# A change to a kernel

A Trainium2 kernel in raw Bass. Each change is traced through the code before it is run; then its result is given, and at the end why.

## The inputs

From the reference program:

~~~python
D_MODEL = 1024
BATCH = 1
SEQ = 256
DEPTH = 1
MOBA_HEADS = 8
HEAD_DIM = 64
MOBA_WIDTH = MOBA_HEADS * HEAD_DIM
MOBA_BLOCK = 256
MOBA_TOPK = 3
MOBA_Q_CHUNK = 32
ROPE_THETA = 500000.0
ROPE_DIM = HEAD_DIM // 4
RWKV_HEADS = 8
RWKV_WIDTH = RWKV_HEADS * HEAD_DIM
RWKV_DECAY_LORA = 64
RWKV_AAA_LORA = 64
RWKV_GATE_LORA = 128
RWKV_SHIFT_WIDTH = 3 * RWKV_WIDTH + RWKV_DECAY_LORA + RWKV_AAA_LORA + RWKV_GATE_LORA
GN_EPS = 64e-5
IN_SIZES = (MOBA_WIDTH, MOBA_WIDTH, MOBA_WIDTH, RWKV_SHIFT_WIDTH, 2 * D_MODEL)
IN_WIDTH = sum(IN_SIZES)
PEER_HEADS = 8
PEER_NKEYS = 128
PEER_EXPERTS = PEER_NKEYS * PEER_NKEYS
PEER_QDIM = 256
PEER_HALF = PEER_QDIM // 2
PEER_TOPK = 16
PEER_CHUNK = 128
RMS_EPS = 1e-6
NEG_INF = -1e30
DEPTH_2 = 2
N_A = DEPTH_2 // 2
N_B = DEPTH_2 - N_A
H_A = 4
DK_A = D_MODEL // H_A
DV_A = 2 * DK_A
WIDTH_A = H_A * DV_A
CHUNK = 128
ROPE_BASE_A = 10000.0
H_B = 16
QK_NOPE = 128
QK_ROPE = 64
V_HEAD = 128
Q_LORA = 768
KV_LORA = 512
Q_BLOCK = 128
def setup_inputs(seed=0):
    out = dict(first_inputs(seed))
    for name, value in second_inputs(seed + 1).items():
        if name != "x":
            out[name + "_2"] = value
    return out
def setup_inputs(seed=0):
    import zlib
    import numpy as np
    out = dict(_drawn_inputs(seed))
    spreads = {}
    factors = {'b_ada': 3.608,
     'norm1_g': 5.059,
     'q_norm_g': 8.0,
     'k_norm_g': 8.0,
     'rwkv_w2': 6.539,
     'rwkv_k_k': 7.695,
     'rwkv_k_a': 4.041,
     'rwkv_ln_g': 8.0,
     'rwkv_ln_b': 32.715,
     'norm2_g': 3.908,
     'b_q_norm_2': 8.0,
     'kv_norm_2': 8.0}
    for name, (base, spread) in spreads.items():
        noise = np.random.default_rng([zlib.crc32(name.encode()), seed]).standard_normal(out[name].shape)
        drawn = base * np.exp(spread * noise) if base else spread * noise
        out[name] = __import__('jax').numpy.asarray(drawn.astype(out[name].dtype))
    for name, factor in factors.items():
        out[name] = (out[name] * factor).astype(out[name].dtype)
    return out
~~~

## The kernel

This version passes the check below. Parts that the changes do not touch are left out, as marked.

~~~python
import concourse.bass as bass
from concourse import mybir
from concourse.alu_op_type import AluOpType as ALU
from contextlib import ExitStack
import numpy as np
F32 = mybir.dt.float32
F32R = mybir.dt.float32r
I32 = mybir.dt.int32
U32 = mybir.dt.uint32
ACT = mybir.ActivationFunctionType
AX = mybir.AxisListType
P = 128
T = 256
NEG = -1e30
PI = float(np.pi)
C1 = {}
# ... lines 17 to 23 stand in the diff
C1A = C1["ident"][0]
C2 = {"cosA": (0, 256), "sinA": (256, 256), "cosB": (512, 256), "sinB": (768, 256), "dec": (1024, 1536)}
C2W = 2560
VEC = {}
# ... lines 28 to 43 left out
KRV = (2, 3, 0, 1, 4, 5)
# ... lines 45 to 65 left out
    for _ in range(4):
# ... lines 67 to 87 left out
CHUNKS = chunk_order()
LATER = CHUNKS.index(("a_qk", 0))
def chunk_size(c):
    kt, nf, _ = WEIGHTS[CHUNKS[c][0]]
# ... lines 92 to 111 left out
def chunk_rounds():
    n, rounds = [0] * MANY, []
    for c in range(len(CHUNKS)):
        s = chunk_slot(c)
        n[s] += 1
        rounds.append(n[s])
    return rounds
ROUND = chunk_rounds()
# ... lines 120 to 125 stand in the diff
    wait_ge = then_inc = dma_start = activation = matmul = transpose = tensor_tensor = tensor_scalar = step
    scalar_tensor_tensor = tensor_copy = reciprocal = reduce_max = reduce_sum = memset = step
    tensor_tensor_scan = max = max_index = match_replace = tensor_single_scalar = step
class Marks:
    def __init__(self, zero):
        self.at, self.bank, self.zero, self.dry = {}, {}, zero, True
    def on(self, name):
        if self.dry:
            return self.at.get(name, (self.zero, 1))
        return self.at[name]
class Lane:
    def __init__(self, q, sem, marks):
        self.q, self.sem, self.marks, self.n, self.met = q, sem, marks, 0, {}
    def wait_ge(self, sem, v):
        if v > self.met.get(sem.name, 0):
            self.met[sem.name] = v
            self.q.wait_ge(sem, v)
    def up(self, name=None):
        self.n += 1
        if name is not None:
            self.mark(name)
        return self.sem, 1
    def mark(self, name):
        self.marks.at[name] = (self.sem, self.n)
    def last(self):
        return self.sem, self.n
class Arena:
    def __init__(self, t, lo, hi):
        self.t, self.at, self.hi = t, lo, hi
    def take(self, n):
        o = self.at
        self.at += n
        assert self.at <= self.hi, (self.at, self.hi)
        return self.t[:, o:o + n]
    def tiles(self, k, n=T):
        return self.take(k * n).rearrange("p (k t) -> p k t", k=k)
def flat(x):
    return x.rearrange("p k t -> p (k t)")
def bc(ap, n):
    return ap.unsqueeze(1).broadcast_to([P, n, T])
def b4(b):
    return b.rearrange("p (q t) -> p q t", q=4)
# ... lines 168 to 171 left out
class Mem:
    def __init__(self, nc, ctx, D, out):
        def sbuf(name, shape, dt=F32):
# ... lines 175 to 185 left out
        self.pe_done, self.dve_done, self.act_done, self.pool_done = (
            sem(n) for n in ("pe_done", "dve_done", "act_done", "pool_done"))
# ... lines 188 to 195 left out
    def cst(self, name, lo=0, hi=None):
        o, w = C1[name]
        return self.con[:, o + lo:o + (w if hi is None else hi)]
    def vc(self, name, i=0, n=1):
        o, _ = VEC[name]
        return self.vec[:, o + i:o + i + n]
    def m4(self, name):
        return self.cst(name).unsqueeze(1).broadcast_to([P, 4, P])
    def tile(self, name):
        return self.ps[self.marks.bank.get(name, 0)][:, :]
# ... lines 206 to 211 left out
    def front(self):
        ar = self.ar
        A = Arena(ar, FEW * PIECE, ARENA)
        self.cA, self.sA, self.tS = A.take(T), A.take(T), A.take(256).rearrange("p (q i) -> p q i", q=4)
# ... lines 216 to 223 left out
        self.al, self.be, self.kd, self.rd, self.zv = (A.tiles(4) for _ in range(5))
        self.XN = ar[:, xn_at:xn_at + 2048].rearrange("p (k t) -> p k t", k=8)
        self.XM = ar[:, xn_at + 2048:xn_at + 4096].rearrange("p (k t) -> p k t", k=8)
        self.Vt = A.take(1024).rearrange("p (t f) -> p t f", t=2)
        prep_at = A.at
# ... lines 229 to 235 stand in the diff
        self.turned["v"] = flat(self.zv).rearrange("p (h f) -> p h f", h=2)
        self.U0 = R.take(1024).rearrange("p (h a k i) -> p h a k i", h=2, a=2, k=4)
        self.WT = R.take(1024).rearrange("p (k t) -> p k t", k=4)
# ... lines 239 to 241 left out
        self.Yy = L.take(1024).rearrange("p (k t) -> p k t", k=4)
        self.AK = [b4(L.take(512)), b4(R.take(512))]
        self.AR = [b4(A.take(512)) for _ in range(4)]
        places_at = self.extra_at = A.at
        self.places = [([b4(A.take(512)) for _ in range(8)], A.take(256).rearrange("p (q i) -> p q i", q=4))
                       for _ in range(2)]
# ... lines 248 to 254 stand in the diff
        self.squares = [Q.tiles(4), Q.tiles(4)]
        self.rot, self.k_root = self.squares
        self.c_sigmoid = flat(self.rot)
        self.sqH, self.rsH = ar[:, places_at:places_at + 2048].rearrange("p (k t) -> p k t", k=8), self.Ysq[:, 0, :]
# ... lines 259 to 268 left out
        at = PEER_BASE + 2 * third
        self.Qp = Arena(ar, at, ARENA).tiles(16)
        self.S = ar[:, at + 4096:at + 8192].rearrange("p (a g n) -> p a g n", a=2, g=16)
# ... lines 272 to 311 left out
        at = B.at
# ... lines 313 to 321 left out
class Feed:
    def __init__(self, split):
        self.split, self.issued, self.taken, self.ni, self.nt = split, 0, 0, 0, 0
    def take(self):
        while self.issued < len(CHUNKS) and self.ni - self.nt < NS and self.issued - self.taken < FEW:
            name, j = CHUNKS[self.issued]
            if name not in RAW:
                if self.split is not None:
                    self.split(self.ni, name, j)
                self.ni += 1
            self.issued += 1
        n = self.nt
        if CHUNKS[self.taken][0] not in RAW:
            self.nt += 1
# ... lines 336 to 342 stand in the diff
    s = n % NS * PIECE
    src, h, l = (x.rearrange("p (k f) -> p k f", k=kt)
                 for x in (m.chunk(c), m.WH[:, s:s + kt * nf * P], m.WL[:, s:s + kt * nf * P]))
    half = max(kt // 2, 1)
    return c, src, h, l, ((0, half), (half, kt))
def half_over(n, i):
    def size(x):
        kt, nf, _ = WEIGHTS[SPLIT[x][0]]
# ... lines 351 to 356 left out
        for _ in range(2 * nf - 1):
# ... lines 358 to 366 left out
        for _ in range(3):
# ... lines 368 to 380 left out
def some(steps, n=1):
    for _ in range(n):
        next(steps, None)
def finish(steps):
    for _ in steps:
        pass
def beside(main, side, ratio):
    due = 0.0
    for _ in main:
# ... lines 390 to 393 left out
def tensor_program(q, m):
    p = Lane(q, m.pe_done, m.marks)
    on, cst, small = m.marks.on, m.cst, m.small
    ident, ones, blk = cst("ident"), cst("ones"), cst("blk")
# ... lines 398 to 405 left out
        m.marks.bank[name] = b
        return m.ps[b][:, :]
    def bank(name, of=ring):
        b = of["ids"][of["at"] % len(of["ids"])]
        of["at"] = (of["at"] + 1) % len(of["ids"])
        return give(b, name)
    def mm(o, pairs, start=True, stop=True, skip=False):
        for i, (l, r) in enumerate(pairs):
            ins = q.matmul(o, l, r, start=start and i == 0, stop=stop and i == len(pairs) - 1, skip_group_check=skip)
        return ins
# ... lines 416 to 420 left out
    def take():
        n = feed.take()
        name, j = SPLIT[n]
        _, _, h, l, halves = split_views(m, n, name, j)
        return n, h, l, halves
    def proj_steps(name, k0, *need, js=None, of=ring, by=None):
        kt, nf, nch = WEIGHTS[name]
        for j in range(nch) if js is None else js:
# ... lines 429 to 431 left out
            tiles = [(name, j * nf + f) for f in range(0, nf, 2)]
            banks = []
            for i, (x, z) in enumerate(halves):
                p.wait_ge(*on(("lo", n, i)))
                if by is not None:
                    p.wait_ge(*on((by, "half", i)))
                for f in range(nf):
# ... lines 439 to 445 left out
                    if z == kt and (g == 1 or f == nf - 1):
                        ins.then_inc(*p.up(tiles[f // 2]))
# ... lines 448 to 454 left out
    def tok_steps(name, k0, *need, of=ring):
        kt, nf, nch = WEIGHTS[name]
        fw = nf * P
        for j in range(nch):
# ... lines 459 to 461 left out
            tiles = [(name, tt, j * fw) for tt in range(2)]
            banks = [bank(tile, of) for tile in tiles]
            for i, (x, z) in enumerate(halves):
                p.wait_ge(*on(("lo", n, i)))
                for tt in range(2):
                    ts = slice(tt * P, (tt + 1) * P)
                    mm3(banks[tt][:, 0:fw], [(RH[:, k0 + k, ts], RL[:, k0 + k, ts], h[:, k, :], l[:, k, :])
                                             for k in range(x, z)], start=i == 0, stop=z == kt).then_inc(*p.up(tiles[tt]))
# ... lines 470 to 474 left out
    def colsum(tile, x, nk, need):
        p.wait_ge(*on(need))
        mm(bank(tile)[:, 0:T], [(ones, x[:, k, :]) for k in range(nk)]).then_inc(*p.up(tile))
    def tile_sums(tag, f, last, sq, x=None):
# ... lines 479 to 481 left out
        p.wait_ge(*on((tag, "squared", f)))
        if x is not None:
            mm(b[:, 0:T], [(ones, x[:, f, :])], start=f == 0, stop=f == last, skip=True)
        ins = mm(b[:, T:2 * T], [(ones, sq[:, f, :])], start=f == 0 and x is None, stop=f == last, skip=True)
        if f == last:
            ins.then_inc(*p.up((tag, "sums")))
    def blksum(tag, src, need):
        s2 = flat(src)
        for f in range(2):
# ... lines 491 to 496 stand in the diff
        w = m.chunk(c).rearrange("p (k f) -> p k f", k=8)
        b = bank(("ada", j))
        p.wait_ge(*on("c wide"))
        p.wait_ge(*m.loaded(c))
        for k in range(8):
            s = slice(32 * (k % 4), 32 * (k % 4) + 32)
# ... lines 503 to 510 left out
    def attention(tag, heads, dv, parts, vof, base, pts, scs, need):
        def scores(h):
# ... lines 513 to 517 left out
            mm(b[:, 128:384], [(x[:, 128:256], k[:, 0:256]) for x, k in pr]).then_inc(*p.up((tag, "sc", h)))
# ... lines 519 to 524 left out
        def values(h):
# ... lines 526 to 529 left out
            mm(b[o:o + dv, 128:256], [(vof(h, 1), pts[h % 2][:, 256:384])], start=False).then_inc(*p.up((tag, "va", h)))
# ... lines 531 to 542 left out
    def turn(nm, src, need, of=ring):
        for h in range(2):
            b = bank(("turned", nm, h), of)
            p.wait_ge(*on(need))
# ... lines 547 to 549 left out
    def quads(tag, hf, ls, rs, *need):
        gs = (2 * hf, 2 * hf + 1)
        banks = [bank((tag, g)) for g in gs]
# ... lines 553 to 560 left out
    def halves_of(tag, hf, w, ls, rs, need):
        gs = (2 * hf, 2 * hf + 1)
        banks = [bank((tag, g)) for g in gs]
        for g in gs:
            p.wait_ge(*on(need(g)))
        for k in range(4):
            for i, g in enumerate(gs):
                lo = 64 * (g % 2)
# ... lines 569 to 571 left out
    def pair(hf):
        ts = slice(hf * P, hf * P + P)
# ... lines 574 to 580 left out
        def cols(x, g, k):
            lo = 64 * (g % 2)
# ... lines 583 to 634 left out
    def states():
        ST, U, WT = m.ST, m.U0, m.WT
        beT, kdT, vT = (m.turned[n] for n in ("be", "kd", "v"))
        for c in range(8):
# ... lines 639 to 651 left out
            for par in range(2):
                lo = 64 * par
# ... lines 654 to 660 left out
            if c < 7:
                p.wait_ge(*on(("out", ("ws", c, 1))))
                outer(bs, beT, lambda par, k, f: U[rb:rb + 32, hf, par, k, :], False).then_inc(*p.up(("state mm", c)))
            if c % 4 == 3:
                p.wait_ge(*on(("out", ("ws", c, 1))))
                gs = (2 * hf, 2 * hf + 1)
                banks = [bank(("y", g)) for g in gs]
                for g in gs:
                    p.wait_ge(*on(("out", ("ar", g))))
                for k in range(4):
                    for i, g in enumerate(gs):
                        lo = 64 * i
                        mm(banks[i][lo:lo + 64, k * P:(k + 1) * P], [(U[:, hf, i, k, :], m.AR[g][:, k, :])],
                           start=k == 0, stop=False, skip=True)
                for k in range(4):
                    for x in range(4):
                        for i, g in enumerate(gs):
                            lo = 64 * i
# ... lines 679 to 685 left out
    def q_sums():
        b = bank("q sums")
        p.wait_ge(*on(("qk squared", 0)))
# ... lines 689 to 692 left out
        ins.then_inc(*p.up("q sums"))
    def partners(f):
# ... lines 695 to 697 left out
            p.wait_ge(*on("k scaled"))
        mm(b, [(cst("rotA"), m.qk[:, f:f + 2, :])]).then_inc(*p.up(("rotA", f)))
    def y_sum(tag, hf, src, need):
# ... lines 701 to 706 stand in the diff
        ada(1)
        ada_sum(0)
        p.wait_ge(*on("x squares"))
        mm(bank(("norm1",))[:, 0:T], [(ones, m.rs)]).then_inc(*p.up(("norm1",)))
# ... lines 711 to 715 left out
        zs = with_dots(chain(proj_steps("in_wag", 0, by="xs"), proj_steps("in_rkv", 0, js=KRV)), dots)
        some(zs, 8)
        p.wait_ge(m.lora_loads, 80)
        for hf in range(2):
# ... lines 720 to 723 left out
        for d, (lo, hi, z, off) in ((1, (64, 128, 0, 0)), (2, (0, 128, 1, 512))):
# ... lines 725 to 730 left out
        for nm, mask in (("sums", "m32i"), ("sums before", "m32s")):
            for f in range(0, 4, 2):
                b = bank((nm, f))
                p.wait_ge(*on(("out", ("lora w", 1))))
                for g in range(2):
                    for hf in range(2):
# ... lines 737 to 743 stand in the diff
        some(fill, 5)
        for hf in range(2):
            for i, _ in enumerate(pair(hf)):
                some(fill, UNITS[hf][i])
# ... lines 748 to 753 left out
        at = attention("moba", 8, 64, lambda h: [(head(m.qk[:, 0:4, :], h), head(m.qk[:, 4:8, :], h))],
                       lambda h, kt: m.Vt[:, kt, 64 * h:64 * h + 64], lambda h: 64 * (h % 2), m.att1[1], m.att1[0],
                       ["qk ready"])
        for i, _ in enumerate(states()):
            some(fill, UNITS[2][i])
            some(dots, DOTS[2][i])
            some(at, HEADS[i])
# ... lines 761 to 773 stand in the diff
        steps = proj_steps("wo", 0, by="mixs")
        for f in range(0, 8, 2):
            some(steps, 4)
# ... lines 777 to 782 left out
    def beside_recurrence():
        yield from tok_steps("in_v", 0, of=side)
        blksum("bonus", m.SQ, "rk product")
        yield
        qk = proj_steps("in_qk", 0, of=side)
        for nm, src in (("v", m.zv), ("al", m.al), ("be", m.be), ("kd", m.kd)):
            turn(nm, src, "rwkv in")
            yield
            next(qk)
            yield
        yield from qk
        yield from proj_steps("in_g", 0, of=side)
    def dot_chunks():
        for _ in range(16):
# ... lines 797 to 799 left out
    def up(b_):
        for r in range(16):
            n, h, l, halves = take()
            tile = ("up", b_, r)
            b = bank(tile)
            for i, (x, z) in enumerate(halves):
                p.wait_ge(*on(("lo", n, i)))
                for e in range(2):
                    fs = slice(e * P, (e + 1) * P)
                    ins = mm3(b[:, e * T:(e + 1) * T], [(h[:, k, fs], l[:, k, fs], RH[:, k, :], RL[:, k, :])
                                                        for k in range(x, z)], start=i == 0 and e == 0,
                              stop=i == 1 and e == 1, skip=True)
                    if e == 0:
                        yield
                ins.then_inc(*p.up(tile))
                p.mark(("used", n, i))
                yield
    def gate(g):
        for t in range(0, T, 8):
            b = bank(("gate", g, t)).rearrange("p (i t) -> p i t", t=8)
            p.wait_ge(*on(("rows j", g, t)))
            p.wait_ge(*on(("rows i", g, t)))
# ... lines 822 to 827 left out
    def down(b_):
        for r in range(16):
            n, h, l, _ = take()
            p.wait_ge(*on(("hidden lo", b_, r)))
            xh, xl = m.HG[r % 2]
            end = b_ == 3 and r == 15
            for e, tt in ((0, 0), (1, 0), (0, 1), (1, 1)) if end else ((0, 0), (0, 1), (1, 0), (1, 1)):
                p.wait_ge(*on(("lo", n, e)))
                ts = slice(tt * P, (tt + 1) * P)
# ... lines 837 to 846 left out
    def peer():
        proj("wq", 0, by="xs2")
        feed.take()
        p.wait_ge(*m.loaded(CHUNKS.index(("sub", 0))))
# ... lines 851 to 883 left out
        banks = [bank(("turn back", k)) for k in range(0, 8, 2)]
# ... lines 885 to 895 left out
        steps = proj_steps(name, k0, by=by)
# ... lines 897 to 904 left out
        steps = tok_steps("a_v", 0)
# ... lines 906 to 913 left out
        steps = proj_steps("a_g", 0)
# ... lines 915 to 943 left out
    def mla():
# ... lines 945 to 954 left out
        steps = proj_steps("uqr", 8, by="qls")
# ... lines 956 to 961 left out
        fill = chain(proj_steps("uqn", 8, js=range(1, 8), of=side), proj_steps("b_g", 0, js=range(1, 8), of=side))
        ring["ids"], ring["at"] = list(range(5)), 0
        def parts(h):
            lo = 64 * (h % 2)
            p.wait_ge(*on(("out", ("uqn", h - h % 2))))
            return [(m.Qn[:, h, :], m.Kn[:, h, :]), (m.Qr[lo:lo + 64, h // 2, :], m.kr[lo:lo + 64, 1, :])]
        for _ in attention("mla", 16, 128, parts, lambda h, kt: m.V3[:, kt, h * P:(h + 1) * P], lambda h: 0, m.att3[1],
                           m.att3[0], ["qr roped"]):
# ... lines 970 to 978 left out
def scalar_program(q, m):
    a = Lane(q, m.act_done, m.marks)
    on, cst, vc, small, tile = m.marks.on, m.cst, m.vc, m.small, m.tile
    RH, RL = m.RH, m.RL
    def AC(o, x, f, name=None, apart=False, **k):
        if not apart:
            a.wait_ge(*a.last())
        q.activation(o, x, f, **k).then_inc(*a.up(name))
    def hi(n, name, j):
        c, src, h, l, halves = split_views(m, n, name, j)
# ... lines 989 to 1022 left out
        AC(o, x, ACT.Sqrt, name, scale=1.0 / n, bias=cst("eps", eps, eps + 1))
# ... lines 1024 to 1061 left out
    def half_of(x, f):
        return flat(x)[:, f * T:(f + 2) * T]
    def front():
# ... lines 1065 to 1074 left out
        def first(k):
            a.wait_ge(*on(("modulation", k)))
            q.activation(RH[:, k, :], m.XN[:, k, :], ACT.Identity, scale=m.mod[:, 48 + k:49 + k],
                         bias=m.mod[:, k:k + 1]).then_inc(*a.up(("xs", "hi", k)))
# ... lines 1079 to 1084 left out
        for _ in range(7):
# ... lines 1086 to 1088 left out
        def shifted(first):
            def each(t, f, n):
                a.wait_ge(*on(t))
                for g in range(2):
                    i = first + f + g
                    q.activation(m.z(i), tile(t)[:, g * T:(g + 1) * T], ACT.Copy,
                                 scale=m.mu_rest[:, i:i + 1]).then_inc(*a.up(("own part", i)))
            return each
        dots = dot_chunks()
        zs = with_dots(chain(walk("in_wag", feed, shifted(0)), walk("in_rkv", feed, shifted(2), KRV)), dots)
# ... lines 1099 to 1105 left out
        for hf in range(2):
# ... lines 1107 to 1123 left out
        for f in range(0, 4, 2):
            t = ("sums", f)
            a.wait_ge(*on(t))
            AC(half_of(m.EL, f), tile(t), ACT.Exp, scale=-e)
            AC(half_of(m.be, f), tile(t), ACT.Exp, ("out", t), scale=e)
        for f in range(0, 4, 2):
# ... lines 1130 to 1152 stand in the diff
                if (hf, i) == (1, 0):
                    a.wait_ge(*on("q sums"))
                    AC(m.q_rms, tile("q sums")[:, 0:16], ACT.Sqrt, ("out", "q sums"), bias=cst("eps", 3, 4))
                    for f in range(2):
                        t = ("k norm", f)
# ... lines 1158 to 1161 left out
        at = attention("moba", 8, evac, m.att1[1], m.att1[0])
# ... lines 1163 to 1176 left out
        steps = walk("pm", feed)
# ... lines 1178 to 1181 left out
        steps = walk("pr", feed)
        for x in range(0, 8, 4):
            some(steps, 8)
            a.wait_ge(*on(("mix", x + 2)))
            q.activation(RH[:, x:x + 4, :], m.MIX[:, x:x + 4, :], ACT.Copy).then_inc(*a.up(("mixs", "hi", x)))
# ... lines 1187 to 1191 left out
    def y_square(hf):
        ts = slice(hf * P, hf * P + P)
        a.wait_ge(*on(("y centred", hf)))
        AC(m.Ysq[:, :, ts], m.Yy[:, :, ts], ACT.Square, ("y squared", hf))
# ... lines 1196 to 1202 stand in the diff
            a.wait_ge(*on(t))
            AC(m.turned[nm][:, h, :], tile(t), ACT.Copy, ("out", t))
    def beside_recurrence():
        yield from walk_tok("in_v", feed, token_copies(m.Vt))
        def queries(t, f, n):
            i, o = f // 4, f % 4
            a.wait_ge(*on(t))
            b = pairs(tile(t))
            q.activation(m.squares[i][:, o:o + n, :], b, ACT.Square).then_inc(*a.up(("qk squared", i)))
            q.activation(m.qk[:, f:f + n, :], b, ACT.Copy, scale=vc("kg" if i else "qg")).then_inc(*a.up(("out", t)))
        yield
        qk = walk("in_qk", feed, queries)
        for nm in ("v", "al", "be", "kd"):
            if nm == "v":
                a.wait_ge(*on("bonus ready"))
                a.wait_ge(*on(("turned", "v", 1)))
            turned(nm)
            yield
            next(qk)
            yield
        yield from qk
        def half_tanh(t, f, n):
            a.wait_ge(*on(t))
            a.wait_ge(*on(("yk", 3) if f < 4 else ("ar", 3) if f < 8 else ("wt", 3)))
            q.activation((m.Gm if f < 8 else m.Gr)[:, f % 8:f % 8 + n, :], pairs(tile(t)), ACT.Tanh,
                         scale=0.5).then_inc(*a.up(("out", t)))
        yield from walk("in_g", feed, half_tanh)
    def dot_chunks():
        for _ in range(16):
# ... lines 1232 to 1234 left out
    def group(g):
        par = g % 2
        lo, ts = 64 * par, slice(g // 2 * P, g // 2 * P + P)
# ... lines 1238 to 1264 left out
    def up(b_):
        for r in range(16):
            feed.take()
            yield
            yield
            yield
            t = ("up", b_, r)
            a.wait_ge(*on(t))
            if b_ == 3:
                a.wait_ge(*on("ids ready"))
            elif b_ == 2:
                a.wait_ge(*on(("hidden lo", 1, r)))
            i0 = 32 * PLACE[b_] + 2 * r
            q.activation(m.H[:, i0:i0 + 2, :], tile(t).rearrange("p (n t) -> p n t", n=2),
                         ACT.Gelu).then_inc(*a.up(("out", t)))
            yield
    def down(b_, before=None):
        def pair(r):
# ... lines 1283 to 1285 left out
            elif before is not None:
                a.wait_ge(*on(("down", before, 14 + r)))
            i0 = 32 * PLACE[b_] + 2 * r
            q.activation(m.HG[r % 2][0], m.H[:, i0:i0 + 2, :], ACT.Copy).then_inc(*a.up(("hidden hi", b_, r)))
# ... lines 1290 to 1355 left out
        steps = walk("a_g", feed, silu)
# ... lines 1357 to 1386 left out
    def mla():
# ... lines 1388 to 1408 left out
        steps = walk("b_q4", feed, with_squares(m.Ql, "ql", 0, (("lat", "ms"))))
# ... lines 1410 to 1420 left out
        fill = chain(walk("uqn", feed, copies(m.Qn), range(1, 8)), walk("b_g", feed, gate, range(1, 8)))
# ... lines 1422 to 1425 left out
        at = attention("mla", 16, lambda h, b, name: AC(m.Qn[:, h, :], b[:, 0:256], ACT.Copy, name), m.att3[1], m.att3[0])
        for i, _ in enumerate(at):
# ... lines 1428 to 1443 left out
def vector_program(q, m):
    v = Lane(q, m.dve_done, m.marks)
    on, cst, vc, small, mod, tile = m.marks.on, m.cst, m.vc, m.small, m.mod, m.tile
    RH, RL = m.RH, m.RL
    def TT(o, x, y, op, name=None):
        v.wait_ge(*v.last())
        q.tensor_tensor(o, x, y, op).then_inc(*v.up(name))
    def TS(o, x, s1, s2, op0, op1, name=None):
        v.wait_ge(*v.last())
        if s2 is None:
            q.tensor_scalar(o, x, s1, None, op0).then_inc(*v.up(name))
        else:
            q.tensor_scalar(o, x, s1, s2, op0, op1).then_inc(*v.up(name))
    def STT(o, x, s, y, op0, op1, name=None):
        v.wait_ge(*v.last())
        q.scalar_tensor_tensor(o, x, s, y, op0, op1).then_inc(*v.up(name))
# ... lines 1460 to 1462 left out
    def REC(o, x, name=None):
        v.wait_ge(*v.last())
        q.reciprocal(o, x).then_inc(*v.up(name))
    def lo(n, name, j):
        if low_on_gpsimd(name, j):
            return
        c, src, h, l, halves = split_views(m, n, name, j)
# ... lines 1470 to 1488 left out
    def scaled(tag, dst, x, scale, rsd, k0, k1):
        v.wait_ge(*v.last())
        for k in range(k0, k1):
            q.scalar_tensor_tensor(dst[:, k, :], x[:, k, :], scale(k), rsd, ALU.mult, ALU.mult).then_inc(*v.up((tag, "scaled", k)))
    def rest(tag, src, shift, half):
        for k in range(4 * half, 4 * half + 4):
            v.wait_ge(*on((tag, "hi", k)))
# ... lines 1496 to 1501 left out
    def attention(tag, heads, scaled_scores, scs):
        def scores(h):
# ... lines 1504 to 1511 left out
            v.wait_ge(*v.last())
            q.reduce_max(n[:, 0:1], s[:, 0:128], AX.X, negate=True).then_inc(*v.up())
            q.reduce_max(n[:, 1:2], s[:, 128:384], AX.X, negate=True).then_inc(*v.up((tag, "max", h)))
        def weights(h):
# ... lines 1516 to 1519 left out
            v.wait_ge(*v.last())
# ... lines 1521 to 1534 left out
    def front():
# ... lines 1536 to 1542 left out
        v.wait_ge(*on("x squared"))
        q.reduce_sum(m.rs, m.XN.rearrange("p k t -> p t k"), AX.X).then_inc(*v.up("x squares"))
        rec_of("norm1", m.rs, ("norm1",), 1.0 / 1024, 1e-6)
        v.wait_ge(*on("rs"))
        v.wait_ge(m.x_load, 16)
        TT(m.XN, m.X, bc(m.rs, 8), ALU.mult)
        def rest_of_first(k):
            v.wait_ge(*on(("xs", "hi", k)))
            q.tensor_tensor(RL[:, k, :], m.XM[:, k, :], RH[:, k, :].bitcast(F32), ALU.subtract).then_inc(*v.up(("xs", "half", k // 4)))
        for k in range(8):
# ... lines 1553 to 1555 left out
            q.scalar_tensor_tensor(mod[:, 48 + k:49 + k], b[:, 0:1], mod[:, 56 + k:57 + k], vc("n1", k),
                                   ALU.add, ALU.mult).then_inc(*v.up())
            q.tensor_tensor(mod[:, k:k + 1], b[:, 1:2], vc("b_ada", k), ALU.add).then_inc(*v.up(("modulation", k)))
# ... lines 1559 to 1562 left out
        for _ in range(7):
            feed.take()
        v.wait_ge(*v.last())
# ... lines 1566 to 1568 left out
        def shifted(first):
            def each(t, f, n):
                for g in range(2):
# ... lines 1572 to 1574 left out
                    q.scalar_tensor_tensor(z, tile(t)[:, g * T:(g + 1) * T - 1], vc("mu", i), z, ALU.mult,
                                           ALU.add).then_inc(*v.up(("z", first + f)))
# ... lines 1577 to 1579 left out
        zs = with_dots(chain(walk("in_wag", feed, shifted(0)), walk("in_rkv", feed, shifted(2), KRV)), dots)
        some(zs, 4)
        angles()
        some(zs, 1)
        v.wait_ge(m.c_load, 16)
# ... lines 1585 to 1626 stand in the diff
        scaled_0 = y_scaled(0)
        for i, _ in enumerate(states()):
            some(fill, UNITS[2][i])
            some(at, HEADS[i])
# ... lines 1631 to 1652 left out
        v.wait_ge(*on(("out", ("in_g", 14))))
        steps = walk("pm", feed, first)
# ... lines 1655 to 1659 left out
        steps = walk("pr", feed, second)
        for x in range(0, 8, 4):
            some(steps, 8)
            v.wait_ge(*on(("mixs", "hi", x)))
# ... lines 1664 to 1673 left out
        REC(m.rsH, m.rsH)
        for half in range(2):
            scaled("xs2", m.sqH, m.X, lambda k: mod[:, 48 + k:49 + k], m.rsH, 4 * half, 4 * half + 4)
# ... lines 1677 to 1682 stand in the diff
        CP(cA, turns.bitcast(I32))
        TS(cA, cA, cst("inv"), None, ALU.mult, None)
        TS(turns, cA, float(1 / (2 * np.pi)), 12582912.0, ALU.mult, ALU.add)
        TS(turns, turns, 12582912.0, None, ALU.subtract, None)
# ... lines 1687 to 1692 left out
    def beside_recurrence():
        yield from walk_tok("in_v", feed)
        for f in range(0, 4, 2):
            t = ("bonus", f // 2)
            v.wait_ge(*on(t))
            v.wait_ge(*on(("z", 12)))
            q.tensor_tensor(m.Aa[:, f:f + 2, :], pairs(tile(t)), m.zv[:, f:f + 2, :], ALU.mult).then_inc(*v.up("bonus ready"))
            v.mark(("out", t))
        yield
        qk = walk("in_qk", feed)
        for _ in range(4):
            yield
            next(qk)
            yield
        yield from qk
        yield from walk("in_g", feed)
    def dot_chunks():
        for j in range(16):
# ... lines 1711 to 1714 left out
            for f in range(2):
                x, i = w[:, 1024 * f:1024 * f + 1024], 16 + 2 * j + f
                v.wait_ge(*on("c wide silu"))
                q.scalar_tensor_tensor(x, x, 1.0, m.cwide, ALU.mult, ALU.mult,
                                       accum_out=mod[:, i:i + 1]).then_inc(*v.up(("adr", j)))
                yield
    def queries(i):
        if 2 <= i < 6:
            k, r = m.qk[:, i + 2, :], m.k_root[:, i - 2, :]
            v.wait_ge(*on(("out", ("k norm", 1))))
# ... lines 1725 to 1727 left out
        if i == 2:
            v.wait_ge(*on(("out", "q sums")))
            REC(m.q_rms, m.q_rms)
        if 6 <= i < 10:
# ... lines 1732 to 1734 left out
            v.wait_ge(*on("rope ready"))
# ... lines 1736 to 1739 left out
    def scaled_scores(h, s, b):
        for tt, (x, z) in enumerate(((0, 128), (128, 384))):
            STT(s[:, x:z], b[:, x:z], m.q_rms[:, 8 * tt + h:8 * tt + h + 1], cst("mask3", x, z), ALU.mult, ALU.add)
    def y_centred(hf):
        y, t = m.Yy[:, :, hf * P:hf * P + P], ("y mean", hf)
        v.wait_ge(*on(t))
        STT(y, b4(tile(t)), -1.0 / 64, y, ALU.mult, ALU.add, ("y centred", hf))
# ... lines 1747 to 1759 stand in the diff
        TT(y, y, m.Gg[:, :, ts], ALU.mult)
    def group(g):
        hf, par = g // 2, g % 2
# ... lines 1763 to 1795 left out
    def states():
        ST, U, Yy = m.ST, m.U0, m.Yy
        v.wait_ge(*v.last())
        q.memset(ST[:, 0, :, :], 0.0).then_inc(*v.up(("state", 0)))
        tS = m.tS
        for c in range(8):
            hf, rb = c // 4, 32 * (c % 4)
            for par in range(2):
# ... lines 1804 to 1806 left out
                q.tensor_tensor(U[rb:rb + 32, hf, par, :, :], tile(t)[rb:rb + 32, 0:256].rearrange("p (q i) -> p q i", q=4),
                                U[rb:rb + 32, hf, par, :, :], ALU.add).then_inc(*v.up(("out", t)))
            yield
            if c < 7:
                v.wait_ge(*on(("state mm", c)))
# ... lines 1812 to 1814 left out
            if c % 4 == 3:
                for g in (2 * hf, 2 * hf + 1):
                    lo, ts = 64 * (g % 2), slice(hf * P, hf * P + P)
# ... lines 1818 to 1821 left out
    def up(b_):
        for _ in range(16):
            feed.take()
            yield
            yield
            yield
            yield
    def gate(g):
        def build(t):
# ... lines 1831 to 1835 left out
            v.wait_ge(*on("ids ready"))
            q.tensor_tensor(m.eq_i[s], cst("iota", 64 * g, 64 * g + 64).unsqueeze(1).broadcast_to([P, 8, 64]),
                            m.ids[:, 0, t:t + 8].unsqueeze(2).broadcast_to([P, 8, 64]),
                            ALU.is_equal).then_inc(*v.up(("eq", g, t)))
            q.tensor_tensor(m.rows_j[s], cst("iota").unsqueeze(1).broadcast_to([P, 8, P]),
                            m.ids[:, 1, t:t + 8].unsqueeze(2).broadcast_to([P, 8, P]),
                            ALU.is_equal).then_inc(*v.up(("rows j", g, t)))
            v.wait_ge(*on(("eq", g, t)))
            q.tensor_tensor(m.rows_i[s], m.eq_i[s], m.ids[:, 2, t:t + 8].unsqueeze(2).broadcast_to([P, 8, 64]),
                            ALU.mult).then_inc(*v.up(("rows i", g, t)))
# ... lines 1846 to 1885 left out
    def routing():
        S, top, ti, tif, cand, bs, bj = m.S, m.top, m.ti, m.tif, m.cand, m.bs, m.bj
# ... lines 1888 to 1928 left out
    def peer():
# ... lines 1930 to 1936 left out
        for tt in range(2):
            t = ("ids", tt)
            ts = slice(tt * P, (tt + 1) * P)
# ... lines 1940 to 1992 left out
    def retention():
        v.wait_ge(m.table_loads, 48)
        def rope(t, f, n):
# ... lines 1996 to 2008 left out
        steps = walk_tok("a_v", feed)
# ... lines 2010 to 2022 left out
        steps = walk("a_g", feed, silu)
# ... lines 2024 to 2061 left out
    def rms(tag, x, nk, gname):
        v.wait_ge(*on((tag, "root")))
        REC(m.rsdB, m.rsdB)
        v.wait_ge(*v.last())
        for k in range(nk):
            q.scalar_tensor_tensor(x[:, k, :], x[:, k, :], vc(gname, k), m.rsdB, ALU.mult, ALU.mult).then_inc(*v.up(tag))
# ... lines 2068 to 2075 left out
    def mla():
# ... lines 2077 to 2080 left out
        steps = walk("b_q4", feed)
# ... lines 2082 to 2093 left out
        steps = walk("uqr", feed)
# ... lines 2095 to 2101 left out
        fill = chain(walk("uqn", feed, None, range(1, 8)), walk("b_g", feed, gate, range(1, 8)))
# ... lines 2103 to 2108 left out
        def heads_rest(i):
            o = (8 + 2 * i) % 16
            v.wait_ge(*on(("os2", "hi", i)))
            q.tensor_tensor(RL[:, o:o + 2, :], m.Qn[:, 2 * i:2 * i + 2, :], RH[:, o:o + 2, :].bitcast(F32),
                            ALU.subtract).then_inc(*v.up(("os2", "half", i // 4)))
        for i, _ in enumerate(attention("mla", 16, scaled_scores, m.att3[0])):
# ... lines 2115 to 2130 left out
def gpsimd_program(q, m):
    g = Lane(q, m.pool_done, m.marks)
    on, cst, small = m.marks.on, m.cst, m.small
    def lo(n, name, j):
        if not low_on_gpsimd(name, j):
            return
        c, src, h, l, halves = split_views(m, n, name, j)
        for i, (x, z) in enumerate(halves):
            g.wait_ge(*on(("hi", n, i)))
            q.tensor_tensor(l[:, x:z, :], src[:, x:z, :], h[:, x:z, :].bitcast(F32),
                            ALU.subtract).then_inc(*g.up(("lo", n, i)))
# ... lines 2142 to 2151 left out
    take_until(CHUNKS.index(("v", 16)))
    barrier(2)
    barrier(3)
    g.mark("pool end")
def sync_program(q, m):
# ... lines 2157 to 2163 stand in the diff
            if b_name in ("ada", "adr"):
                s.wait_ge(*on((b_name, b_j)))
            elif b_name == "sub":
                s.wait_ge(*on("sub used"))
            else:
                s.wait_ge(*on(("lo", SPLIT.index((b_name, b_j)), 1)))
        if c == CHUNKS.index(("in_rkv", KRV[1])):
            for dst, src in ((m.lw[:, 0:512], m.D["w2a2"]), (m.lw[:, 512:1024], m.D["g2"]), (m.con[:, C1A:], m.D["con"][:, C1A:]),
                             (m.sA.bitcast(I32), m.D["pos"]), (m.w0[0:1, :], m.D["w0row"])):
                q.dma_start(dst, src).then_inc(m.lora_loads, 16)
# ... lines 2174 to 2178 left out
        if c == LATER + FEW:
            s.wait_ge(*on(("hidden lo", 0, 15)))
            s.wait_ge(*on(("hidden lo", 2, 0)))
# ... lines 2182 to 2220 left out
def constants():
    a = np.zeros((P, C1W), np.float32)
    def put(name, v):
        o, w = C1[name]
        a[:, o:o + w] = v
    r = np.arange(P)
    row, col = r[:, None], r[None, :]
# ... lines 2228 to 2241 left out
    put("rotB", rot)
    put("mXd", (row // 16 == col // 16) & (col < row))
    put("mXo", (row // 32 == col // 32) & (row // 16 != col // 16) & (col < row))
    put("mYd", (row // 16 == col // 16) & (row < col))
    put("m32s", (row // 32 == col // 32) & (row < col))
# ... lines 2247 to 2252 stand in the diff
    for h in range(2):
        for s in range(2):
            inv[64 * h + 8 * s:64 * h + 8 * s + 8] = e
    put("inv", inv[:, None])
    put("sel", (row % 32 == 0))
# ... lines 2258 to 2280 left out
    def tile(w, nf):
        k, f = w.shape
        kt, nch = k // P, f // (nf * P)
        return np.ascontiguousarray(w.reshape(kt, P, nch, nf * P).transpose(2, 1, 0, 3)).reshape(nch, P, kt * nf * P)
# ... lines 2285 to 2293 left out
    W["in_rkv"] = tile(win[:, z0:z0 + 1536], 2)
    W["in_v"] = tile(win[:, 1024:1536], 2)
    W["in_qk"] = tile(win[:, 0:1024], 2)
    W["in_g"] = tile(win[:, 3328:5376], 2)
# ... lines 2298 to 2312 left out
    up = i["kv_w_up_2"].reshape(512, 16, 256)
# ... lines 2314 to 2365 left out
~~~

## The check

Each version is built for the chip and then run in the instruction-level simulator with its race detector on. The run must end, and the outputs must be finite and agree with the reference within bounds. A version can fail by a data race, a semaphore race, a deadlock, NaN or inf, wrong values, a read of memory that it has not written, or a refusal by the build. The simulator fills memory that was never written with NaN and refuses most reads of bytes that still belong to an earlier tile.

## Change 1, to the kernel above

~~~diff
--- before.py
+++ after.py
@@ -17,7 +17,7 @@
 _o = 0
 for _n, _w in (("ones", 128), ("sel", 1), ("inv", 1), ("eps", 4), ("ident", 128), ("blk", 128), ("rotA", 128),
                ("rotB", 128), ("mXd", 128), ("mXo", 128), ("mYd", 128), ("m32s", 128), ("m32i", 128), ("mask3", 384),
-               ("iota", 128)):
+               ("iota", 128), ("spread", 128)):
     C1[_n] = (_o, _w)
     _o += _w
 C1W = _o
@@ -120,6 +120,11 @@
 def chunk_before(c):
     s = chunk_slot(c)
     return next((b for b in range(c - 1, -1, -1) if chunk_slot(b) == s), None)
+def dma_order():
+    lo, hi = CHUNKS.index(("in_v", 0)), CHUNKS.index(("adr", 15)) + 1
+    def free(c):
+        return chunk_before(c) + (0.5 if CHUNKS[c][0] == "adr" else -1.5)
+    return list(range(lo)) + sorted(range(lo, hi), key=free) + list(range(hi, len(CHUNKS)))
 class Dry:
     def step(self, *a, **k):
         return self
@@ -229,7 +234,7 @@
         self.zk, self.KK, self.Bt, self.EL, self.SQ, self.RN = (A.tiles(4) for _ in range(6))
         self.LT = A.take(1024).rearrange("p (h f) -> p h f", h=2)
         self.zl = A.tiles(2)
-        self.rs = self.RN[:, 0, :]
+        self.rs = self.kk = self.RN[:, 0, :]
         self.Lc = self.LT.rearrange("p h f -> p (h f)").rearrange("p (k t) -> p k t", k=4)
         R = Arena(ar, prep_at, A.at)
         self.turned = {n: R.take(1024).rearrange("p (h f) -> p h f", h=2) for n in ("al", "be", "kd")}
@@ -248,7 +253,8 @@
         S = Arena(ar, places_at, A.at)
         self.Gr = S.tiles(8)
         self.att1 = [S.take(384) for _ in range(3)], [S.take(384) for _ in range(2)]
-        self.Om, self.Ysq, self.Yrt = S.tiles(4), S.tiles(4), S.tiles(4)
+        self.Om, self.Ysq = S.tiles(4), S.tiles(4)
+        self.Yrt = [S.take(P) for _ in range(2)]
         self.Gm = self.XN
         self.qk = self.X
         Q = Arena(ar, st_at, st_at + 2048)
@@ -336,7 +342,7 @@
         self.taken += 1
         return n
 def low_on_gpsimd(name, j):
-    return name == "in_g" or name == "in_rkv" and j >= 4 or name == "u" and j < 32 and j % 4 != 3
+    return name == "in_g" or name == "u" and j < 32 and j % 4 != 3
 def split_views(m, n, name, j):
     kt, nf, _ = WEIGHTS[name]
     c = CHUNKS.index((name, j))
@@ -491,6 +497,13 @@
             b = bank((tag, f))
             p.wait_ge(*on(need))
             mm(b, [(blk, s2[:, f * 512:(f + 1) * 512])]).then_inc(*p.up((tag, f)))
+    def head_sums(o, src, ts, need):
+        p.wait_ge(*on(need))
+        for k in range(4):
+            ins = mm(o[32 * k:32 * k + 32, 0:ts.stop - ts.start], [(blk[:, 0:P:4], src[:, k, ts])])
+        return ins
+    def spread(o, rows, k):
+        return mm(o, [(cst("spread")[32 * k:32 * k + 32, :], rows[32 * k:32 * k + 32, :])])
     def ada(j):
         feed.take()
         c = CHUNKS.index(("ada", j))
@@ -701,6 +714,15 @@
         b = bank((tag, hf))
         p.wait_ge(*on(need))
         mm(b4(b), [(blk, src[:, :, hf * P:(hf + 1) * P])]).then_inc(*p.up((tag, hf)))
+    def y_var(hf):
+        o = bank(("y var", hf))
+        head_sums(o, m.Ysq, slice(hf * P, hf * P + P), ("y squared", hf)).then_inc(*p.up(("y var", hf)))
+    def y_inverse(hf):
+        o = bank(("y inverse", hf))
+        p.wait_ge(*on(("y inverses", hf)))
+        for k in range(4):
+            ins = spread(o[:, k * P:(k + 1) * P], m.Yrt[hf], k)
+        ins.then_inc(*p.up(("y inverse", hf)))
     def front():
         p.wait_ge(m.con_load, 16)
         ada(0)
@@ -737,7 +759,14 @@
                         ins = mm(b[:, g * T + hf * P:g * T + (hf + 1) * P], [(m.LT[:, hf, (f + g) * P:(f + g + 1) * P], cst(mask))])
                 ins.then_inc(*p.up((nm, f)))
         some(zs, 4)
-        blksum("kk norm", m.SQ, "kk squared")
+        head_sums(bank("kk norm"), m.SQ, slice(0, T), "kk squared").then_inc(*p.up("kk norm"))
+        some(zs, 8)
+        for f in range(0, 4, 2):
+            o = bank(("kk inverse", f))
+            p.wait_ge(*on("kk inverses"))
+            for g in range(2):
+                ins = spread(o[:, g * T:(g + 1) * T], m.kk, f + g)
+            ins.then_inc(*p.up(("kk inverse", f)))
         finish(zs)
         ring["ids"], ring["at"] = [0, 1, 2, 3, 4, 7], 0
         fill = beside_recurrence()
@@ -761,13 +790,17 @@
             if i == 9:
                 y_sum("y mean", 0, m.Yy, ("out", ("y", 1)))
             if i == 11:
-                y_sum("y var", 0, m.Ysq, ("y squared", 0))
+                y_var(0)
+            if i == 13:
+                y_inverse(0)
         some(fill)
         y_sum("y mean", 1, m.Yy, ("out", ("y", 3)))
         finish(fill)
         steps = proj_steps("pm", 8, "oms")
         some(steps, 2)
-        y_sum("y var", 1, m.Ysq, ("y squared", 1))
+        y_var(1)
+        some(steps, 4)
+        y_inverse(1)
         finish(steps)
         ring["ids"], ring["at"] = list(range(7)), 0
         proj("pr", 12, "ors")
@@ -1130,23 +1163,26 @@
             t = ("sums before", f)
             a.wait_ge(*on(t))
             AC(half_of(m.al, f), tile(t), ACT.Exp, ("out", t), scale=-e)
+        some(zs, 5)
+        a.wait_ge(*on("kk norm2"))
+        AC(m.kk, m.kk, ACT.Sqrt, "kk norms")
+        some(zs, 4)
         for k in range(4):
             AC(m.Lc[:, k, :], m.Aa[:, k, :], ACT.Identity, "key factors", scale=vc("k_a", k), bias=small[:, 16 + k:17 + k])
-        some(zs, 5)
-        a.wait_ge(*on("kk norm2"))
-        AC(m.RN, m.RN, ACT.Sqrt, "kk norms")
-        a.wait_ge(*on("angle"))
-        AC(m.sA, m.cA, ACT.Sin)
-        AC(m.cA, m.cA, ACT.Abs, "angle abs")
         finish(zs)
-        a.wait_ge(*on("angle cos"))
-        AC(m.cA, m.cA, ACT.Sin, "rope ready")
         fill = beside_recurrence()
         some(fill, 5)
         for hf in range(2):
             for i, _ in enumerate(zip(group(2 * hf), group(2 * hf + 1))):
                 some(fill, UNITS[hf][i])
                 some(dots, DOTS[hf][i])
+                if (hf, i) == (0, 2):
+                    a.wait_ge(*on("angle"))
+                    AC(m.sA, m.cA, ACT.Sin)
+                    AC(m.cA, m.cA, ACT.Abs, "angle abs")
+                if (hf, i) == (0, 6):
+                    a.wait_ge(*on("angle cos"))
+                    AC(m.cA, m.cA, ACT.Sin, "rope ready")
                 if (hf, i) == (0, 11):
                     for k in range(4):
                         AC(m.Aa[:, k, :], m.Aa[:, k, :], ACT.Identity, "bonus and shift", bias=vc("ln_b", k))
@@ -1196,7 +1232,7 @@
     def y_root(hf):
         t = ("y var", hf)
         a.wait_ge(*on(t))
-        AC(m.Yrt[:, :, hf * P:hf * P + P], b4(tile(t)), ACT.Sqrt, ("out", t), scale=1.0 / 64, bias=cst("eps", 1, 2))
+        AC(m.Yrt[hf], tile(t)[:, 0:P], ACT.Sqrt, ("out", t), scale=1.0 / 64, bias=cst("eps", 1, 2))
     def turned(nm):
         for h in range(2):
             t = ("turned", nm, h)
@@ -1585,42 +1621,50 @@
         v.wait_ge(*on("c wide sigmoid"))
         TT(m.cwide, m.cwide, m.c_sigmoid, ALU.mult, "c wide silu")
         some(zs, 7)
-        Bt, zr, zk = m.Bt, m.rd, m.zk
+        zr, zk = m.rd, m.zk
+        some(zs, 3)
+        def keyed(x):
+            v.wait_ge(*v.last())
+            for k in range(4):
+                q.scalar_tensor_tensor(x[:, k, :], zk[:, k, :], vc("k_k", k), x[:, k, :], ALU.mult, ALU.mult).then_inc(*v.up())
+        v.wait_ge(*on("kk norm"))
+        TS(m.kk, tile("kk norm")[:, 0:T], 1e-24, None, ALU.max, None, "kk norm2")
+        v.mark(("out", "kk norm"))
+        v.wait_ge(*on(("out", ("sums before", 2))))
+        keyed(m.al)
+        some(zs, 2)
+        v.wait_ge(*on("kk norms"))
+        REC(m.kk, m.kk, "kk inverses")
         some(zs, 4)
-        for f in range(2):
-            t = ("kk norm", f)
-            v.wait_ge(*on(t))
-            q.tensor_scalar(flat(m.RN)[:, f * 512:(f + 1) * 512], tile(t), 1e-24, None, ALU.max).then_inc(*v.up("kk norm2"))
-            v.mark(("out", t))
         v.wait_ge(*on("key factors"))
         TT(m.kd, zk, m.Lc, ALU.mult)
         TT(m.kd, m.kd, m.be, ALU.mult)
+        some(zs, 4)
         TT(m.be, m.Aa, m.be, ALU.mult)
-        v.wait_ge(*v.last())
-        for x in (m.be, m.al):
-            for k in range(4):
-                q.scalar_tensor_tensor(x[:, k, :], zk[:, k, :], vc("k_k", k), x[:, k, :], ALU.mult, ALU.mult).then_inc(*v.up())
-        some(zs, 4)
-        v.wait_ge(*on("kk norms"))
-        REC(m.RN, m.RN)
-        TT(m.be, m.be, m.RN, ALU.mult)
-        STT(m.al, m.al, -1.0, m.RN, ALU.mult, ALU.mult, "al be")
-        some(zs, 4)
-        v.wait_ge(*on("angle abs"))
-        TS(m.cA, m.cA, -1.0, PI / 2, ALU.mult, ALU.add, "angle cos")
+        keyed(m.be)
+        finish(zs)
+        fill = beside_recurrence()
+        some(fill, 1)
+        for f in range(0, 4, 2):
+            t = ("kk inverse", f)
+            v.wait_ge(*on(t))
+            TT(half_of(m.be, f), half_of(m.be, f), tile(t), ALU.mult)
+            STT(half_of(m.al, f), half_of(m.al, f), -1.0, tile(t), ALU.mult, ALU.mult, "al be")
+            v.mark(("out", t))
         TT(m.rd, zr, m.EL, ALU.mult, "rwkv in")
-        finish(zs)
         v.wait_ge(*v.last())
         for k in range(4):
             q.scalar_tensor_tensor(m.SQ[:, k, :], m.rd[:, k, :], vc("r_k", k), m.kd[:, k, :], ALU.mult,
                                    ALU.mult).then_inc(*v.up("rk product"))
         CP(m.state_decay, m.EL.rearrange("p k (c s) -> p k c s", s=32)[:, :, :, 31])
-        fill = beside_recurrence()
-        some(fill, 5)
+        some(fill, 4)
         for hf in range(2):
             for i, _ in enumerate(zip(group(2 * hf), group(2 * hf + 1))):
                 some(fill, UNITS[hf][i])
                 some(dots, DOTS[hf][i])
+                if (hf, i) == (0, 4):
+                    v.wait_ge(*on("angle abs"))
+                    TS(m.cA, m.cA, -1.0, PI / 2, ALU.mult, ALU.add, "angle cos")
                 if hf == 1:
                     queries(i)
         at = attention("moba", 8, scaled_scores, m.att1[0])
@@ -1677,6 +1721,8 @@
             rest("xs2", m.sqH, lambda k: mod[:, 24 + k:25 + k], half)
         v.mark("xs2")
         barrier(1)
+    def half_of(x, f):
+        return flat(x)[:, f * T:(f + 2) * T]
     def angles():
         cA, turns = m.cA, m.sA
         v.wait_ge(m.lora_loads, 80)
@@ -1747,13 +1793,14 @@
         v.mark(("out", t))
     def y_scaled(hf):
         ts = slice(hf * P, hf * P + P)
-        y, r = m.Yy[:, :, ts], m.Yrt[:, :, ts]
+        y, t = m.Yy[:, :, ts], ("y inverse", hf)
         v.wait_ge(*on(("out", ("y var", hf))))
-        REC(r, r)
-        yield
-        v.wait_ge(*v.last())
+        REC(m.Yrt[hf], m.Yrt[hf], ("y inverses", hf))
+        yield
+        v.wait_ge(*on(t))
+        r = b4(tile(t))
         for k in range(4):
-            q.scalar_tensor_tensor(y[:, k, :], y[:, k, :], vc("ln_g", k), r[:, k, :], ALU.mult, ALU.mult).then_inc(*v.up())
+            q.scalar_tensor_tensor(y[:, k, :], y[:, k, :], vc("ln_g", k), r[:, k, :], ALU.mult, ALU.mult).then_inc(*v.up(("out", t)))
         yield
         v.wait_ge(*on("bonus and shift"))
         TT(y, y, m.Aa[:, :, ts], ALU.add)
@@ -2157,7 +2204,8 @@
     s = Lane(q, m.stored, m.marks)
     on = m.marks.on
     q.dma_start(m.Xt[:, :], m.D["xT"]).then_inc(m.x_load, 16)
-    for c, (name, j) in enumerate(CHUNKS):
+    for c in dma_order():
+        name, j = CHUNKS[c]
         before = chunk_before(c)
         if before is not None:
             b_name, b_j = CHUNKS[before]
@@ -2247,6 +2295,7 @@
     put("m32i", (row // 32 == col // 32) & (row <= col))
     tri = np.where(col <= row, 0.0, NEG)
     put("mask3", np.concatenate([tri, np.zeros((P, P)), tri], 1))
+    put("spread", row % 32 == col // 64 * 16)
     put("iota", col * np.ones((P, 1)))
     inv = np.zeros(P, np.float32)
     e = np.float32(500000.0) ** (-(np.arange(8, dtype=np.float32) * np.float32(2.0)) / np.float32(16))
~~~

### Trace

1. Hunks in order.
   - Constant `spread` [128,128] is appended to `C1`.
   - `dma_order()` permutes loads from `in_v` to `adr` 15.
   - `kk` aliases `rs` = `RN[:, 0, :]`.
   - `Yrt` becomes two [128,128] tiles.
   - `low_on_gpsimd` drops `in_rkv`.
   - Tensor queue: `head_sums`, `spread`, `y_var`, `y_inverse`, the tiles `kk norm`, `("kk inverse", f)` and `("y inverse", hf)`.
   - Scalar queue: a smaller `kk` Sqrt, later key factors, Sin calls moved into the groups, `y_root` on 128 columns.
   - Vector queue: `keyed`, reordered kk work, `half_of`, "angle cos" moved, `y_scaled` reading PSUM.
   - Sync: the loop over `dma_order()`. Constants: `put("spread", ...)`.

2. Arithmetic of `head_sums`. `blk[:, 0:P:4]` takes columns 0,4,..,124, so 32 outputs; assuming `blk` is the 64-wide block mask, outputs 0-15 sum head 2k and 16-31 head 2k+1. k=0 writes partitions 0-31, k=1 32-63, k=3 96-127; all 128 rows of the 256 (or 128) columns are written. `spread` has a one where `row % 32 == col // 64 * 16`: row 32k feeds columns 0-63 and row 32k+16 columns 64-127. The result is the head sum on all 64 lanes of each head, as `blksum` gave. Values match.

3. Do the four `start=True` matmuls of `head_sums` destroy one another? The Trainium skill's PSUM page says `first_mm` clears bits, not data, over the written quadrants. Each k owns one quadrant and nothing accumulates later, so no sum is lost.

4. `spread` in `y_inverse`: k=0..3 use stationary rows 32k, hence four row tiles, and all write one bank, columns 128k. The same PSUM page says different row tiles cannot access one bank at the same time, and that software must order them. The `kk inverse` pair does likewise, rows 32f and 32f+32. No semaphore stands between the matmuls; only queue order does. On silicon this is a real hazard at 128 or 256 columns. The destinations are disjoint columns, so a byte-range race check sees no overlap, and TensorE completes matmuls in program order by the Trainium skill's TensorE page. Whether the race detector models row-tile concurrency is not printed. This stays the main risk.

5. Is `spread` loaded before use? It lies after `iota`, past `C1A`, and arrives by `m.con[:, C1A:]` on `lora_loads`; the tensor queue has `p.wait_ge(m.lora_loads, 80)` before the kk work. Covered. The 512 bytes per partition of growth is offset in no printed total; the sum cannot be formed.

6. kk chain. Vector TS writes `m.kk` after `on("kk norm")` and marks "kk norm2"; scalar waits for it, Sqrt marks "kk norms"; vector waits, REC marks "kk inverses"; tensor waits, then `spread`. Vector waits `("kk inverse", f)` before reading PSUM and marks `("out", t)` for the bank. The earlier readers of `rs` (`norm1`, XN scaling) lie behind the waits leading here. Every link is named and written.

7. Values of be, al, kd. `al` is scaled after `("out", ("sums before", 2))`. `kd` uses old `be` (exp) and `Lc`, then `be = Aa*be`, `keyed(m.be)`, times the inverse; `al` times -1 times the inverse. Same products as before. `half_of` gives 512 columns against a 512-column tile; one PSUM input each, legal. `("rwkv in")` still comes after both, so `turn` reads finished data, and `zk` is read before its overlay `turned` is written.

8. Overwrites: `Lc` shares `LT`. Scalar writes it after "sums before" was waited for, so the tensor reads are over. `SQ` is rewritten for "rk product" after vector met `kk inverse`, later on the tensor queue than `head_sums`. `EL` is read by "rwkv in" and `state_decay` before the remaining `some(fill, 4)`. Holds.

9. Deadlock among the kk waits? Assuming four steps per chunk (seven chunks, 28): vector reaches kk norm after 4+1+7+3=15 counted steps, REC after 17, key factors after 21. Tensor issues kk norm, eight more steps, then waits "kk inverses". Scalar passes "kk norm2" as soon as vector's TS is done, needing nothing from the eight steps. After `kk inverse` one chunk remains on tensor, so one bank, and the initial ring does not plausibly wrap onto the two held banks before vector releases them. Some step counts stand in omitted lines; no cycle is visible.

10. `some(fill, 1)` now precedes "rk product". `bonus` on vector comes after `in_v`'s token steps, and blksum waits for "rk product"; one step of `walk_tok` does not reach that wait. No cycle.

11. Angles: vector at (0,4) waits for "angle abs" that scalar issues at (0,2); scalar at (0,6) waits for "angle cos" from (0,4). `queries` reads "rope ready" only at hf 1. Index 11 exists in the same loop, so 2, 4 and 6 are reached.

12. y chain: `y_root` writes all of `Yrt[hf]` from `[:, 0:P]`, which `y_var` wrote. REC marks "y inverses"; `y_inverse(0)` at i=13 waits for it; vector waits for `("y inverse", hf)` and marks out. Where vector steps `scaled_0` is left out, so the relation to i=13 cannot be settled. `y_inverse(1)` follows six `pm` steps, which the feed's lookahead should supply. `Yrt` begins at the same arena place and is smaller.

13. `dma_order`: for one slot, key(c2)=c1+offset and key(c1)=b1+offset; order flips only if c1 is `adr`, c2 is not, and c1-b1 is 2 or less. `FEW` slots are plainly more than two, though the slot function is left out. The sync queue still waits for the previous owner's `lo` or `adr` mark. Moving `in_rkv` lo to vector keeps the mark names, and both engines use one predicate.

14. Weighing: names, values and overlays close. The riskiest new access is `spread`'s row tiles sharing one bank, ordered by queue order and disjoint columns only; it would be met first at `kk inverse`, as a bank conflict. The printed lines show no byte-level race or cycle, so a pass is the likelier forecast, with that conflict as the chief alternative.

Verdict before the run: it passes the check (chance of passing: 60 in 100).

### Result

The version failed with a data race.

~~~text
PsumBankConflict: PSUM bank conflict (core 0): PE WRITE(ps6) and the earlier PE WRITE(ps6) both use PSUM bank 6, partitions 0-31, and nothing orders them: the earlier instruction is PE instruction #402 and engine PE is only synchronized with PE instructions through #305. PSUM collision: two Tensor Engine matmuls from different row tiles (stationary operands at SBUF partitions 0 and 32, tiling mode 32x128) write the same PSUM bank quadrant (partitions 0-127 and 0-127) without ordering. The PE array runs different row tiles of one tiling mode concurrently; on trn2 this is NRT error 1004 (PSUM_COLLISION) at 4 or more fp32 columns per matmul and silently wrong sums at 1-2 columns.
Prior Instruction I-6458 :  PE Matmult wait:S[dve_done]>=86 out=[dt.float32@ps6_set:[[512, 128], [1, 256]]] in=[dt.float32@ar_set+22784:[[36200, 32], [1, 256]], dt.float32@con_set+1798:[[1926, 32], [1, 128]]] start_tensor_calc=True stop_tensor_calc=True tile_size=(32, 128) tile_position=(0, 0) 
Current Instruction I-6459 :  PE Matmult out=[dt.float32@ps6_set+256:[[512, 128], [1, 256]]] in=[dt.float32@ar_set+1181184:[[36200, 32], [1, 256]], dt.float32@con_set+63430:[[1926, 32], [1, 128]]] start_tensor_calc=True stop_tensor_calc=True tile_size=(32, 128) tile_position=(32, 0)  update:S[pe_done]++1
~~~

## Trying a fix

Step 4 found it: #402, the `kk inverse` matmul on stationary partitions 0-31, and its successor on 32-63 both write ps6, with PE synchronized only through #305. A repair can supply completion ordering between row tiles; `y_inverse` makes the same slip with four.

~~~diff
--- before.py
+++ after.py
@@ -504,4 +504,5 @@
         return ins
     def spread(o, rows, k):
+        p.wait_ge(*p.last())
         return mm(o, [(cst("spread")[32 * k:32 * k + 32, :], rows[32 * k:32 * k + 32, :])])
     def ada(j):
@@ -722,6 +723,5 @@
         p.wait_ge(*on(("y inverses", hf)))
         for k in range(4):
-            ins = spread(o[:, k * P:(k + 1) * P], m.Yrt[hf], k)
-        ins.then_inc(*p.up(("y inverse", hf)))
+            spread(o[:, k * P:(k + 1) * P], m.Yrt[hf], k).then_inc(*p.up(("y inverse", hf)))
     def front():
         p.wait_ge(m.con_load, 16)
@@ -766,6 +766,5 @@
             p.wait_ge(*on("kk inverses"))
             for g in range(2):
-                ins = spread(o[:, g * T:(g + 1) * T], m.kk, f + g)
-            ins.then_inc(*p.up(("kk inverse", f)))
+                spread(o[:, g * T:(g + 1) * T], m.kk, f + g).then_inc(*p.up(("kk inverse", f)))
         finish(zs)
         ring["ids"], ring["at"] = [0, 1, 2, 3, 4, 7], 0
~~~

Each `spread` matmul now increments `pe_done`, and the next waits for that count before it writes the bank. The wait names only earlier PE work, so it adds no cycle, and the last increment leaves each mark on the final matmul. No space is added. The conflict stopped the run early, so a second fault in the `y inverse` chain, the moved angles or `dma_order` may still show; most of those links trace cleanly. Chance of passing: 77 in 100.

The patched version passed the check.

The pass confirms that completion waits clear the conflict, and neither the `y inverse` chain nor `dma_order` then failed; the patched version was not run on a chip. It cures the fault and keeps the change. It orders slightly more than needed: `p.wait_ge(*p.last())` also stands before the first `spread` of each bank, where this rule does not ask for it. `y_inverse` was mended too, though no run tested that hunk alone.

## Why change 1 failed

The deciding rule is on the Trainium skill's PSUM page: different row tiles may not access one PSUM bank at the same time, and software must synchronize them. Disjoint columns still share the bank. A chip is harmed too: the page gives error 1004 at 4 or more fp32 columns per matmul (not run on a chip). The old `blksum` used all 128 rows of `blk`, so it had a single row tile.

The trace in hindsight. Step 4 found the place and even called it "a real hazard". It then set against this that "TensorE completes matmuls in program order" and that the destinations are "disjoint columns". Neither helps: completion order is not exclusive execution, and the rule concerns the bank, not bytes. It left open whether the detector models row tiles; the message shows that it does, and the result counts the conflict as a data race. Step 14 then ranked the fault below a pass.

Step 13's "`FEW` slots are plainly more than two" was not shown: neither the value of `FEW` nor the slot function is printed.

The first run stopped before it could report on `y_inverse`. In the patched version its four matmuls take the same wait inside `spread`.

To carry over. When a change slices the stationary operand to fewer than 128 rows, so that matmuls run in different row tiles, check that no two of them from different row tiles of one tiling mode write the same 32-partition quadrant of one PSUM bank without a completion wait or an explicit drain between them; disjoint columns and queue order do not suffice.
